# A change to a kernel

A Trainium2 kernel in raw Bass. Each change is traced through the code before it is run; then its result is given, and at the end why.

## The inputs

From the reference program:

~~~python
D_MODEL = 2048
BATCH = 1
SEQ = 256
DEPTH = 2
DEC_BATCH = 8
DEC_SEQ = 8
PAST_LEN = 2048
PAGE_SIZE = 128
N_MIXERS = 2
N_DELTA_LAYERS = (DEPTH + 1) // N_MIXERS
N_POOL_LAYERS = DEPTH // N_MIXERS
EXPAND = 2
D_INNER = EXPAND * D_MODEL
HEAD_DIM = 128
N_QK_HEADS = D_MODEL // HEAD_DIM
N_V_HEADS = D_INNER // HEAD_DIM
QK_DIM = N_QK_HEADS * HEAD_DIM
CONV_WIDTH = 4
CONV_DIM = 2 * QK_DIM + D_INNER
DELTA_IN_DIM = CONV_DIM + D_INNER + 2 * N_V_HEADS
CHUNK = 64
POOL_WINDOWS = (2, 4, 8, 16)
N_POOL_GROUPS = len(POOL_WINDOWS)
POOL_GROUP_DIM = D_INNER // N_POOL_GROUPS
POOL_BUF = max(POOL_WINDOWS) - 1
NORM_EPS = 1e-6
kernel_name = 'hybrid_gated_delta_pool_decoder_step'
_drawn_inputs = setup_inputs
def setup_inputs(seed: int = 0) -> dict:
    key = jax.random.key(seed)
    ks = jax.random.split(key, 20)
    f32 = jnp.float32
    nd, npl = N_DELTA_LAYERS, N_POOL_LAYERS
    dt = jnp.exp(jax.random.uniform(ks[7], (nd, N_V_HEADS), f32, np.log(1e-3), np.log(1e-1)))
    return {
        'x_prompt': jax.random.normal(ks[0], (BATCH, SEQ, D_MODEL), f32),
        'x_sample': jax.random.normal(ks[1], (DEC_BATCH, DEC_SEQ, D_MODEL), f32),
        'state_delta': 0.1 * jax.random.normal(ks[2], (nd, DEC_BATCH, N_V_HEADS, HEAD_DIM, HEAD_DIM), f32),
        'cache_conv': jax.random.normal(ks[3], (nd, DEC_BATCH, CONV_WIDTH - 1, CONV_DIM), f32),
        'cache_pool': jax.random.normal(ks[4], (npl, DEC_BATCH, POOL_BUF, D_INNER), f32),
        'norm_w': 1.0 + 0.02 * jax.random.normal(ks[5], (DEPTH, D_MODEL), f32),
        'final_norm_w': 1.0 + 0.02 * jax.random.normal(ks[6], (D_MODEL,), f32),
        'delta_w_in': jax.random.normal(ks[8], (nd, D_MODEL, DELTA_IN_DIM), f32) * D_MODEL ** -0.5,
        'delta_conv_w': jax.random.normal(ks[9], (nd, CONV_WIDTH, CONV_DIM), f32) * CONV_WIDTH ** -0.5,
        'delta_a_log': jnp.log(jax.random.uniform(ks[10], (nd, N_V_HEADS), f32, 1.0, 16.0)),
        'delta_dt_bias': dt + jnp.log(-jnp.expm1(-dt)),
        'delta_o_norm_w': 1.0 + 0.02 * jax.random.normal(ks[11], (nd, HEAD_DIM), f32),
        'delta_w_out': jax.random.normal(ks[12], (nd, D_INNER, D_MODEL), f32) * D_INNER ** -0.5,
        'pool_w_in': jax.random.normal(ks[13], (npl, D_MODEL, 2 * D_INNER), f32) * D_MODEL ** -0.5,
        'pool_w_group': jax.random.normal(ks[14], (npl, N_POOL_GROUPS, POOL_GROUP_DIM, POOL_GROUP_DIM), f32) * POOL_GROUP_DIM ** -0.5,
        'pool_scale': 1.0 + 0.02 * jax.random.normal(ks[15], (npl, D_INNER), f32),
        'pool_w_out': jax.random.normal(ks[16], (npl, D_INNER, D_MODEL), f32) * D_INNER ** -0.5,
    }
def setup_inputs(seed=0):
    import zlib
    import numpy as np
    out = dict(_drawn_inputs(seed))
    spreads = {}
    factors = {'final_norm_w': 2.789, 'delta_o_norm_w': 4.822, 'pool_scale': 6.801}
    for name, (base, spread) in spreads.items():
        noise = np.random.default_rng([zlib.crc32(name.encode()), seed]).standard_normal(out[name].shape)
        drawn = base * np.exp(spread * noise) if base else spread * noise
        out[name] = __import__('jax').numpy.asarray(drawn.astype(out[name].dtype))
    for name, factor in factors.items():
        out[name] = (out[name] * factor).astype(out[name].dtype)
    return out
~~~

## The kernel

This version passes the check below. Parts that the changes do not touch are left out, as marked.

~~~python
import concourse.bass as bass
from concourse import mybir
P = 128
NPT, NSEQ, SLEN = 256, 8, 8
T = NPT + NSEQ * SLEN
DM, DI = 2048, 4096
KT = DM // P
NH = DM // P
QKV = 2 * DM + DI
TAPS = 4
SW = SLEN + TAPS - 1
S_AT = NPT + TAPS - 1
# ... lines 13 to 23 left out
S_LEVELS = 3
PK = 4
LEAD = 2
# ... lines 27 to 29 left out
HEADS = 4
# ... lines 31 to 38 left out
def build(nc, x_prompt, x_sample, state_delta, cache_conv, cache_pool, norm_w, final_norm_w, delta_w_in,
          delta_conv_w, delta_a_log, delta_dt_bias, delta_o_norm_w, delta_w_out, pool_w_in, pool_w_group,
          pool_scale, pool_w_out, y_prompt, y_sample, new_sd_p, new_cc_p, new_cp_p, new_sd_s, new_cc_s, new_cp_s):
    def place(at, name, shape, dt=F32):
        size = 1 if dt == U8 else 4
        for n in shape:
            size *= n
        t = nc.alloc_sbuf_tensor_at(name, [P] + list(shape), dt, offset=at[0])
        at[0] += (size + 31) // 32 * 32
        return t
    m = [(nc.sbuf_base + 31) // 32 * 32]
    xhi = place(m, "xhi", [KT, T], F32R)
    xlo = place(m, "xlo", [KT, T], F32R)
    wraw = place(m, "wraw", [4, PK * 256])
    whi = place(m, "whi", [4, PK * 256], F32R)
    wlo = place(m, "wlo", [4, PK * 256], F32R)
    branch = place(m, "branch", [2 * KT, T])
    ident = place(m, "ident", [P])
# ... lines 57 to 82 left out
    lmat = place(a, "lmat", [5, P])
    xm = place(a, "xm", [5, P])
    ym = place(a, "ym", [5, P])
    p1 = place(a, "p1", [5, P])
# ... lines 87 to 108 left out
    tri_p = place(g, "tri_p", [P])
    tri_s = place(g, "tri_s", [P])
    blk_s = place(g, "blk_s", [P])
# ... lines 112 to 117 stand in the diff
    ge = place(g, "ge", [3, 32])
    gg = place(g, "gg", [3, 32])
    gcs = place(g, "gcs", [3, 32])
# ... lines 121 to 142 left out
    ps = nc.alloc_psum_tensor("ps", [P, 8, 512], F32)
    D0, D1, D2, D3 = (ps[:, n, :] for n in (4, 5, 6, 7))
# ... lines 145 to 147 left out
    def E(name):
        if name not in sems:
            sems[name] = nc.alloc_semaphore(name)
        return sems[name]
    w_in = delta_w_in[0].rearrange("(k p) c -> p k c", p=P)
# ... lines 153 to 159 left out
    def blocks(v, n):
        return v.rearrange("p (u c) -> p u c", u=n)
# ... lines 162 to 172 left out
    def load(sp, n, slot, halves):
# ... lines 174 to 176 left out
        for dst, src in halves:
            sp.dma_start(dst, src).then_inc(E(f"w_landed{slot}"), 16)
    def one_block(slot, w3, k0, c1):
        dst = wraw[:, slot, :].rearrange("p (k c) -> p k c", k=PK)
        return ((dst[:, 0:2, :], w3[:, k0:k0 + 2, bass.ds(c1, 256)]),
                (dst[:, 2:4, :], w3[:, k0 + 2:k0 + 4, bass.ds(c1, 256)]))
    def split_hi(act, n, slot, width=1024):
        act.wait_ge(E(f"w_landed{slot}"), (n - slot) * 8 + 32)
        if not (isinstance(n, int) and n < 4):
            act.wait_ge(E("w_used"), n - 3)
        nc.scalar.activation(whi[:, slot, 0:width], wraw[:, slot, 0:width], ACT.Copy).then_inc(E("w_hi"), 1)
    def split_lo(dve, n, slot, width=1024):
        dve.wait_ge(E("w_hi"), n + 1)
        nc.vector.tensor_tensor(wlo[:, slot, 0:width], wraw[:, slot, 0:width], whi[:, slot, 0:width].bitcast(F32),
                                ALU.subtract).then_inc(E("w_lo"), 1)
    def k_tile(slot, k_w, hi, lo, k_x, pair, first, last):
        mm = nc.tensor.matmul
        for h in range(2):
            w = slice(256 * k_w + P * h, 256 * k_w + P * h + P)
            o = ps[:, 2 * pair + h, 0:T]
            mm(o, whi[:, slot, w], hi[:, k_x, :], start=first, stop=False)
            mm(o, whi[:, slot, w], lo[:, k_x, :], start=False, stop=False)
            done = mm(o, wlo[:, slot, w], hi[:, k_x, :], start=False, stop=last)
        return done
    sq_tok = convout[:].rearrange("p n c -> p (n c)")[:, 0:768].rearrange("p (m c) -> p m c", m=2)
    with nc.Block() as block:
        @block.sync
        def _(sp):
            def two_blocks(slot, k0, c1, c2):
                dst = wraw[:, slot, :].rearrange("p (k c) -> p k c", k=PK)
                return ((dst[:, :, 0:P], w_in[:, k0:k0 + PK, bass.ds(c1, P)]),
                        (dst[:, :, P:2 * P], w_in[:, k0:k0 + PK, bass.ds(c2, P)]))
# ... lines 209 to 211 left out
            for src, r, n in ((norm_w.rearrange("n (k c) -> (n k) c", c=P), 0, 32),
                              (final_norm_w.rearrange("(k c) -> k c", c=P), 32, 16),
                              (pool_scale[0].rearrange("(k c) -> k c", c=P), 48, 32), (delta_o_norm_w, 80, 1)):
                sp.dma_start(vrow[r:r + n, :], src).then_inc(E("rows_in"), 16)
            for h in range(2):
                sp.dma_start(crow[:, h, :], delta_conv_w[0, 2 * h:2 * h + 2, :].rearrange(
                    "j (n c) -> (j n) c", c=P)).then_inc(E("rows_in"), 16)
# ... lines 219 to 226 stand in the diff
                for n0, n1, c0 in ((0, 1, i * P), (1, 2, i * P + DM), (2, 4, i * 256 + 2 * DM)):
                    sp.dma_start(cc_in[0:24, n0:n1, :].rearrange("p n c -> p (n c)"), cc[:, bass.ds(c0, (n1 - n0) * P)]
                                 ).then_inc(E("cc_landed"), 16)
            def head_piece(i, n, j):
                load(sp, n + j, j % 4, two_blocks(j, PK * j, i * P, i * P + DM) if j < 4 else
                     one_block(j % 4, w_in, PK * (j % 4), i * 256 + (2 * DM if j < 8 else QKV)))
# ... lines 233 to 250 left out
            def cache_store(i):
                sp.wait_ge(E("cc_out"), i + 1)
                s_rows, p_rows = new_cc_s[0].rearrange("b r c -> (b r) c"), new_cc_p[0, 0]
                for n0, n1, c0 in ((0, 1, i * P), (1, 2, i * P + DM), (2, 4, i * 256 + 2 * DM)):
                    v = cc_out[:, n0:n1, :].rearrange("p n c -> p (n c)")
                    sp.dma_start(s_rows[:, bass.ds(c0, (n1 - n0) * P)], v[0:24, :]).then_inc(E("cc_dma"), 16)
                    sp.dma_start(p_rows[:, bass.ds(c0, (n1 - n0) * P)], v[24:27, :]).then_inc(E("cc_dma"), 16)
# ... lines 258 to 305 left out
        def _(pool):
            gp = nc.gpsimd
            for t in (ident, mask_p, tri_p, blk_s):
                gp.memset(t[:], 0.0 if t in (ident, mask_p) else 1.0).then_inc(E("consts"), 1)
            gp.memset(ones[:], 1.0).then_inc(E("consts"), 1)
            gp.memset(minushalf[:], -0.5).then_inc(E("consts"), 1)
            gp.memset(lv[:], 1.0).then_inc(E("consts"), 1)
            gp.memset(seqmask[:], 1.0).then_inc(E("consts"), 1)
# ... lines 314 to 318 left out
            keep_where(ident[:], ident[:], 0, [[-1, P]], 1, 1.0, ALU.not_equal).then_inc(E("ident"), 1)
# ... lines 320 to 326 left out
            pool.wait_ge(E("ident"), 1)
            for h in range(2):
                gp.tensor_copy(shift[:, 64 * h:64 * h + 64], ident[:, 64:P]).then_inc(E("consts"), 1)
            pool.wait_ge(E("consts"), 16)
            for step, (base, pattern, cm) in enumerate(((0, [[-SLEN, NSEQ]], 1), (SLEN - 1, [[SLEN, NSEQ]], -1))):
# ... lines 332 to 344 left out
            gp.tensor_copy(level[:], lv[:]).then_inc(E("c_all"), 1)
            pool.wait_ge(E("x_lo"), KT)
            pool.wait_ge(E("ht_saved"), 16)
            gp.memset(convin[:, :, 0:TAPS - 1], 0.0).then_inc(E("conv_zero"), 1)
# ... lines 349 to 354 stand in the diff
                pool.wait_ge(E("ident"), 1)
                for u in range(5):
                    last = gp.tensor_tensor(xm[:, u, :], ident[:], ones[:], ALU.mult)
                last.then_inc(E("x_init"), 1)
                pool.wait_ge(E("sum_sb"), n)
                gp.tensor_tensor(small[:, 8:14], small[:, 0:6], minushalf[:, 0:6], ALU.pow).then_inc(E("rnorm"), 1)
                pool.wait_ge(E("rnorm"), n)
                pool.wait_ge(E("cur"), n)
                gp.tensor_tensor(small[:, 16:20].rearrange("p (v c) -> p v c", v=2),
                                 small[:, 8:10].rearrange("p (o c) -> p o c", o=1).to_broadcast([P, 2, 2]),
                                 cur[:, EGC:EGC + 4].rearrange("p (v c) -> p v c", v=2), ALU.mult)
                gp.tensor_tensor(small[:, 20:21], small[:, 10:11], cur[:, EGC + 4:EGC + 5], ALU.mult).then_inc(E("rqe"), 1)
                pool.wait_ge(E("dec"), n)
                pool.wait_ge(E("qk_r"), n)
                for v in range(2):
                    gp.tensor_tensor(amat[:, 2 * v:2 * v + 2, :], qk_r[:, 0:2, :], dec[:, 2 * v:2 * v + 2, :], ALU.mult)
                gp.tensor_tensor(amat[:, 4, :], qk_r[:, 2, :], dec[:, 4, :], ALU.mult).then_inc(E("a_mat"), 1)
                pool.wait_ge(E("k_tok"), n)
                gp.tensor_tensor(k_m[:], k_tok[:, 2:3, :].to_broadcast([P, NSEQ, P]), wide(seqmask[:], NSEQ), ALU.mult
# ... lines 374 to 376 left out
                gp.tensor_tensor(sv, sv, wide(cur[:, EGL + 4:EGL + 20], 16), ALU.mult).then_inc(E("s_scaled"), 1)
                pool.wait_ge(E("osum_sb"), n)
                gp.tensor_tensor(small[:, 32:37], small[:, 24:29], minushalf[:, 0:5], ALU.pow).then_inc(E("ro"), 1)
                pool.wait_ge(E("ro"), n)
                gp.tensor_tensor(small[:, 40:41], ones[:, 0:1], ones[:, 0:1], ALU.mult).then_inc(E("pool_round"), 1)
# ... lines 382 to 385 left out
        def _(act):
            sc = nc.scalar
            for k in range(0, KT, 2):
                act.wait_ge(E("tiles_t"), k + 1)
                sc.activation(ht[:, k, :], ps[:, 4 + k % 4, 0:T], ACT.Copy).then_inc(E("even_tiles"), 1)
# ... lines 391 to 393 left out
                sc.activation(sq[:, k % 4, :], ht[:, k, :], ACT.Square).then_inc(E("sq_even"), 1)
            act.wait_ge(E("odd_tiles"), KT // 2)
            act.dma_start(ht_dram, ht[:].rearrange("p k t -> p (k t)")).then_inc(E("ht_saved"), 16)
# ... lines 397 to 403 stand in the diff
            split_hi(act, HEADS, 0)
            split_hi(act, HEADS + 1, 1)
            act.wait_ge(E("gvec_in"), 32)
            sc.activation(gvec[:, 0, :], gvec[:, 0, :], ACT.Exp).then_inc(E("g_act"), 1)
            act.wait_ge(E("graw"), 1)
            sc.activation(gt[:], graw[:, :, 0:32], ACT.Tanh, scale=0.5).then_inc(E("g_act"), 1)
# ... lines 410 to 413 left out
            act.wait_ge(E("g_act"), 4)
            sc.activation(ge[:], ge[:], ACT.Ln, bias=1.0).then_inc(E("g_act"), 1)
            split_hi(act, HEADS + 2, 2)
# ... lines 417 to 427 stand in the diff
                return not isinstance(i, int)
            def qk_evac(i, used):
# ... lines 430 to 432 left out
                sc.activation(convin[:, 0:2, TAPS - 1:S_AT], ps[:, 0:2, 0:NPT], ACT.Copy)
                sc.activation(conv_strips(convin, 0, 2, TAPS - 1, SLEN), toks(ps[:, 0:2, NPT:T]), ACT.Copy
                              ).then_inc(E("qk_evac"), 1)
            def v_evac(i, used):
# ... lines 437 to 439 left out
                sc.activation(convin[:, 2:4, TAPS - 1:S_AT], ps[:, 2:4, 0:NPT], ACT.Copy)
                sc.activation(conv_strips(convin, 2, 4, TAPS - 1, SLEN), toks(ps[:, 2:4, NPT:T]), ACT.Copy
                              ).then_inc(E("v_evac"), 1)
            def z_evac(i, used):
# ... lines 444 to 446 left out
                sc.activation(zraw[:], ps[:, 0:2, 0:T], ACT.Copy).then_inc(E("z_evac"), 1)
            def cc_evac(i):
# ... lines 449 to 451 left out
                sc.activation(conv_strips(convin, 0, 4, 0, TAPS - 1),
                              D0[:, 384:480].rearrange("p (n b r) -> p n b r", n=4, b=NSEQ), ACT.Copy
                              ).then_inc(E("cc_evac"), 1)
            def cc_tail(i):
# ... lines 456 to 459 left out
                sc.activation(tail[:, :, 0:24].rearrange("p n (b r) -> p n b r", b=NSEQ),
                              conv_strips(convin, 0, 4, SLEN, TAPS - 1), ACT.Copy)
                sc.activation(tail[:, :, 24:27], convin[:, :, NPT:NPT + 3], ACT.Copy).then_inc(E("tail"), 1)
            def cc_store(i):
                if loop_of(i):
# ... lines 465 to 470 stand in the diff
                    last = sc.activation(dst[:, 4, :], D1[:, 0:P], ACT.Copy)
                last.then_inc(E(name), 1)
# ... lines 473 to 475 left out
            def delta(n, split, cached, next_decays):
# ... lines 477 to 483 left out
                for q in range(2):
                    sc.activation(samp[:, q, :].rearrange("p (o b s) -> p o b s", o=2, b=NSEQ),
                                  sample_cols(q, q + 1).to_broadcast([P, 2, NSEQ, SLEN]), ACT.Copy)
                sc.activation(samp[:, 2, :].rearrange("p (o b s) -> p o b s", o=2, b=NSEQ), sample_cols(2, 4), ACT.Copy
# ... lines 488 to 490 left out
                for q, bank in ((1, D1), (0, D0)):
# ... lines 492 to 500 left out
                sc.activation(k_t[:], blocks(D3[:, 0:384], 3), ACT.Copy)
                sc.activation(kq_in[:, 0, :], D3[:, 256:320], ACT.Copy)
                sc.activation(kq_in[:, 1, :], samp[:, 0, 0:64], ACT.Copy).then_inc(E("k_t"), 1)
                split(3)
                act.wait_ge(E("xt"), (n - 1) * LEVELS + 1)
                copy_units(ym, "y", True)
                act.wait_ge(E("at_ps"), n)
                sc.activation(a_t[:, 0:4, :], blocks(D2, 4), ACT.Copy)
# ... lines 509 to 515 stand in the diff
                    copy_units(ym, "y", k < S_LEVELS)
                    if k == 2:
                        act.wait_ge(E("ksqs_ps"), n)
                        sc.activation(ksqs[:], blocks(D3[:, 0:256], 2), ACT.Copy).then_inc(E("ksqs"), 1)
                act.wait_ge(E("u0_ps"), n)
                sc.activation(u_m[:], blocks(D1[:, 0:384], 3), ACT.Copy).then_inc(E("u0"), 1)
# ... lines 522 to 526 left out
                sc.activation(s_p[:], blocks(D0[:, 0:256], 2), ACT.Copy).then_inc(E("s0"), 1)
                split(9)
                act.wait_ge(E("u1_ps"), n)
                sc.activation(u_m[:, 0:2, :], blocks(D2[:, 0:256], 2), ACT.Copy).then_inc(E("u1"), 1)
# ... lines 531 to 533 left out
                for u in range(5):
                    sc.activation(p1[:, u, :], o_m[:, u, :], ACT.Square, accum_out=small[:, 48 + u:49 + u]
# ... lines 536 to 538 left out
                sc.activation(small[:, 60:61], ones[:, 0:1], ACT.Copy).then_inc(E("act_round"), 1)
            act.wait_ge(E("x_lo"), KT)
            act.wait_ge(E("ht_saved"), 16)
# ... lines 542 to 548 stand in the diff
            cc_store(0)
            for j in range(10, 12 + LEAD):
                split_hi(act, HEADS + j, j % 4)
            z_evac(0, HEADS + 12)
            act.wait_ge(E("t_exp"), 1)
            decays(1)
            sc.activation(small[:, 61:62], ones[:, 0:1], ACT.Copy).then_inc(E("act_round"), 1)
            with act.Fori(1, NH) as i:
                def split(j, i=i):
                    split_hi(act, i * 12 + (HEADS + LEAD + j), (LEAD + j) % 4)
                    if j == 3:
                        qk_evac(i, i * 12 + (HEADS + 4))
                    if j == 8:
                        v_evac(i, i * 12 + (HEADS + 8))
# ... lines 563 to 566 left out
                z_evac(i, i * 12 + (HEADS + 12))
            delta(NH, lambda j: None, lambda: None, lambda: None)
        @block.vector
        def _(dve):
            v = nc.vector
            for k in range(1, KT, 2):
                dve.wait_ge(E("tiles_t"), k + 1)
                v.tensor_copy(ht[:, k, :], ps[:, 4 + k % 4, 0:T]).then_inc(E("odd_tiles"), 1)
# ... lines 575 to 580 left out
            v.tensor_scalar(vecs[:, V_SCALE:V_O + 1], ps[:, 1, V_SCALE:V_O + 1], 0.5, None, ALU.mult).then_inc(E("vecs"), 1)
            cw = ps[:, 2, 0:256].rearrange("p (t n) -> p t n", t=TAPS)
# ... lines 583 to 589 left out
            v.tensor_scalar(rb[:], ps[:, 0, 0:T], 1.0 / DM, EPS, ALU.mult, ALU.add).then_inc(E("ms"), 1)
# ... lines 591 to 594 left out
            def low_x(k):
                dve.wait_ge(E("x_hi"), k + 1)
                v.tensor_tensor(xlo[:, k, :], sq[:, k % 4, :], xhi[:, k, :].bitcast(F32), ALU.subtract
                                ).then_inc(E("x_lo"), 1)
            for k in range(KT):
                if k >= 4:
                    dve.wait_ge(E("x_lo"), k - 3)
                v.scalar_tensor_tensor(sq[:, k % 4, :], ht[:, k, :], vecs[:, k:k + 1], rb[:], ALU.mult, ALU.mult
# ... lines 603 to 618 stand in the diff
            v.tensor_tensor(gy[:], graw[:, :, 32:64], gvec[:, 1:2, :].to_broadcast([P, 3, 32]), ALU.add).then_inc(E("gy"), 1)
            split_lo(dve, HEADS + 2, 2)
            split_lo(dve, HEADS + 3, 3)
            dve.wait_ge(E("g_act"), 2)
            def put(col0, src):
                v.tensor_copy(table[:, :, col0:col0 + 4].rearrange("p h (v c) -> p h v c", v=2),
                              src[:, 0:2, :].rearrange("p c (h v) -> p h v c", v=2))
                for q in range(2):
                    last = v.tensor_copy(table[64 * q:64 * q + 64, :, col0 + 4],
                                         src[64 * q:64 * q + 64, 2, :].rearrange("p (h v) -> p h v", v=2)[:, :, q])
# ... lines 629 to 639 left out
            split_lo(dve, HEADS + 4, 0)
            split_lo(dve, HEADS + 5, 1)
            v.tensor_scalar(gy[:], gt[:], -0.5, -0.5, ALU.mult, ALU.add)
            v.tensor_scalar(ge[:], gt[:], 0.25, 0.25, ALU.mult, ALU.add).then_inc(E("g_vec"), 1)
# ... lines 644 to 650 stand in the diff
            v.tensor_tensor(gt[:], gl3, gcs[:], ALU.subtract).then_inc(E("g_vec"), 1)
            put(GC, gcs)
            v.tensor_copy(table[:, :, EGL:EGL + 4].rearrange("p h (c v) -> p h c v", v=2),
                          gl3[:, 0:2, :].rearrange("p c (h v) -> p h c v", v=2))
            v.tensor_copy(table[:, :, EGL + 4:EGL + 20].rearrange("p h (b v) -> p h b v", v=2),
                          D3[:, 0:256].rearrange("p (b h v) -> p h b v", b=NSEQ, v=2))
            dve.wait_ge(E("g_vec"), 5)
# ... lines 658 to 665 stand in the diff
            def conv_weights(i):
                v.tensor_copy(cwcur[:], convw[:, bass.ds(i, 1), :, :].rearrange("p h q t -> p (h q) t"))
                v.tensor_copy(gc_next[:], table[:, bass.ds(i, 1), GC:GC + 5].rearrange("p h c -> p (h c)")
# ... lines 669 to 690 left out
            def delta(n, d, split, conv_next, weights_next, decays_next):
# ... lines 692 to 708 left out
                v.tensor_scalar(vb[:, 4, :], D1[:, 384:512], cur[:, HBETA + 4:HBETA + 5], None, ALU.mult).then_inc(E("vb"), 1)
                dve.wait_ge(E("rnorm"), n)
                v.tensor_tensor(k_tok[:], blocks(D1[:, 0:384], 3), wide(small[:, 11:14], 3), ALU.mult).then_inc(E("k_tok"), 1)
# ... lines 712 to 721 left out
                v.tensor_tensor(qk_r[:], blocks(D1[:, 0:384], 3), wide(small[:, 8:11], 3), ALU.mult).then_inc(E("qk_r"), 1)
# ... lines 723 to 725 left out
                v.copy_predicated(xm[:], level[:, 0:1, :].to_broadcast([P, 5, P]), lmat[:]).then_inc(E("x"), 1)
# ... lines 727 to 771 left out
                v.tensor_tensor(o_m[:, 1:4:2, :], blocks(D0[:, 0:256], 2), o_m[:, 1:4:2, :], ALU.add).then_inc(E("o_all"), 1)
                conv_next(1, 0)
                dve.wait_ge(E("s1_ps"), n)
                for q in range(2):
                    last = v.scalar_tensor_tensor(s_p[:, q, :], s_p[:, q, :], cur[:, EGL + 2 + q:EGL + 3 + q],
                                                  D1[:, P * q:P * q + P], ALU.mult, ALU.add)
# ... lines 778 to 796 left out
                dve.wait_ge(E("ot_ps"), n)
                b = branch[:, bass.ds(d * 2, 2), :]
# ... lines 799 to 805 stand in the diff
            for half in range(2):
                for j in range(TAPS):
                    conv(0, half, j)
            decay_exponents(0)
            v.tensor_copy(small[:, 62:63], ones[:, 0:1]).then_inc(E("dve_round"), 1)
            with dve.Fori(1, NH) as i:
                delta(i, i - 1, lambda j, i=i: split_lo(dve, i * 12 + (HEADS + LEAD + j), (LEAD + j) % 4),
# ... lines 813 to 815 left out
        def _(pe):
            mm = nc.tensor.matmul
            tr = nc.tensor.transpose
            def one(out, lhsT, rhs):
                return mm(out, lhsT, rhs, start=True, stop=True)
            pe.wait_ge(E("ident"), 1)
            pe.wait_ge(E("x_in"), 48)
            for k in range(KT):
                if k >= 4:
                    pe.wait_ge(E("odd_tiles" if k % 2 else "even_tiles"), (k - 4) // 2 + 1)
                b = ps[:, 4 + k % 4, :]
                tr(b[:, 0:P], xtok[:, 0, P * k:P * k + P], ident[:])
                tr(b[:, P:2 * P], xtok[:, 1, P * k:P * k + P], ident[:])
                tr(b[:, 2 * P:T], xtok[0:64, 2, P * k:P * k + P], ident[0:64, 0:64]).then_inc(E("tiles_t"), 1)
                if k == 3:
                    pe.wait_ge(E("rows_in"), 96)
                    tr(ps[:, 1, 0:V_O + 1], vrow[0:V_O + 1, :], ident[0:V_O + 1, 0:V_O + 1]).then_inc(E("vecs_ps"), 1)
                    for h in range(2):
                        last = tr(ps[:, 2, P * h:P * h + P], crow[:, h, :], ident[:])
                    last.then_inc(E("vecs_ps"), 1)
                if k >= 3:
# ... lines 837 to 839 left out
                    mm(ps[:, 0, 0:T], ones[:], sq[:, q % 4, :], start=q == 0, stop=False).then_inc(E("sq_used"), 1)
            for q in range(KT - 3, KT):
                pe.wait_ge(E("sq_odd" if q % 2 else "sq_even"), q // 2 + 1)
                mm(ps[:, 0, 0:T], ones[:], sq[:, q % 4, :], start=False, stop=q == KT - 1).then_inc(E("sq_used"), 1)
            for k in range(KT):
# ... lines 845 to 858 stand in the diff
            pe.wait_ge(E("ms"), 1)
            def project(i, at, count):
                for p in range(at, at + count):
                    job, k = p // KT, p % KT
                    n = i * 12 + (HEADS + p // PK)
                    if k == 0 and not isinstance(i, int):
                        pe.wait_ge(E(("z_evac", "v_evac", "qk_evac")[job]), i if job < 2 else i + 1)
                    if k == 0 and isinstance(i, int) and job == 2:
                        pe.wait_ge(E("qk_evac"), 1)
                    if k % PK == 0:
                        pe.wait_ge(E("w_lo"), n + 1)
                    last = k_tile((p // PK) % 4, k % PK, xhi, xlo, k, job % 2, k == 0, k == KT - 1)
                    if k % PK == PK - 1:
                        last.then_inc(E("w_used"), 1)
            def cache_in(i):
                for q in range(4):
                    last = tr(D0[:, 384 + 24 * q:408 + 24 * q], cc_in[0:24, q, :], ident[0:24, 0:24])
                last.then_inc(E("cc_t"), 1)
            def cache_out(i):
                pe.wait_ge(E("tail"), i + 1)
                pe.wait_ge(E("ident"), 1)
                for q in range(4):
                    last = tr(D3[0:27, P * q:P * q + P], tail[:, q, :], ident[:])
                last.then_inc(E("cc_o"), 1)
            pe.wait_ge(E("gtail"), 1)
            pe.wait_ge(E("consts"), 16)
            one(D1[:, 0:64], shift[:], gtail[:]).then_inc(E("g_pe"), 1)
            project(0, 0, 16)
            pe.wait_ge(E("gg"), 1)
            for q in range(3):
                one(D2[:, 32 * q:32 * q + 32], (tri_p if q < 2 else tri_s)[:], gg[:, q, :])
            for q in range(3):
                one(D2[:, 96 + 32 * q:128 + 32 * q], (ones if q < 2 else blk_s)[:], gg[:, q, :])
            one(D3[:, 0:256], ones[0:64, :], gsb[0:64, :, :].rearrange("p b h -> p (b h)")).then_inc(E("g_pe"), 1)
            project(0, 16, 8)
            pe.wait_ge(E("gct"), 1)
            tr(D1[0:80, 0:P], gct[:], ident[:]).then_inc(E("g_pe"), 1)
# ... lines 896 to 905 stand in the diff
            def delta(n, fill, cached_landed, cached_in, cached_out, cached_gone):
                fill(10)
# ... lines 908 to 910 left out
                tr(D0[:, 0:P], silu[:, 0, 0:P], ident[:])
                tr(D0[:, P:2 * P], silu[:, 0, P:2 * P], ident[:])
                tr(D0[:, 2 * P:3 * P], samp[:, 0, :], ident[:])
                cached_in()
                tr(D1[:, 0:P], silu[:, 1, 0:P], ident[:])
                tr(D1[:, P:2 * P], silu[:, 1, P:2 * P], ident[:])
                tr(D1[:, 2 * P:3 * P], samp[:, 1, :], ident[:])
                tr(D1[:, 3 * P:4 * P], samp[:, 2, :], ident[:])
                for u in range(4):
                    last = tr(D2[:, P * u:P * u + P], silu[:, 2 + u // 2, P * (u % 2):P * (u % 2) + P], ident[:])
# ... lines 921 to 923 left out
                for u in range(3):
                    last = tr(D3[:, P * u:P * u + P], k_tok[:, u, :], ident[:])
# ... lines 926 to 929 left out
                for u in range(3):
                    last = one(D0[:, P * u:P * u + P], k_t[:, u, :], k_t[:, u, :])
                last.then_inc(E("kk_ps"), 1)
                pe.wait_ge(E("vb"), n)
                for u in range(3):
                    q = silu[:, 0, P * u:P * u + P] if u < 2 else samp[:, 0, :]
                    last = one(D1[:, P * u:P * u + P], q, k_t[:, u, :])
                last.then_inc(E("qk_ps"), 1)
                fill(3)
                def units(dst0, dst1, lhs, rhs, name, samples):
                    for u in range(5 if samples else 4):
# ... lines 941 to 946 stand in the diff
                        last = tr(o, src[:, u, :], ident[:])
                    last.then_inc(E(name), 1)
                pe.wait_ge(E("x"), (n - 1) * LEVELS + 1)
                turned(D0, D1, xm, "xt", True)
                fill(1)
                pe.wait_ge(E("a_mat"), n)
                turned(D2, D3, amat, "at_ps", True)
# ... lines 954 to 960 stand in the diff
                        pe.wait_ge(E("a_t"), n)
                    units(D2, D3, p1, xm, f"lx{k}", s)
                    fill(2 if k == 1 else 1)
                    pe.wait_ge(E("x"), (n - 1) * LEVELS + (k + 1))
                    turned(D0, D1, xm, "xt", s)
                    if k == 2:
                        pe.wait_ge(E("state_landed"), n * 32)
                        pe.wait_ge(E("x"), (n - 1) * LEVELS + 3)
                        for b in range(NSEQ):
                            if b == NSEQ // 2:
                                fill(1)
                            for q in range(2):
                                o = D3[:, 0:256].rearrange("p (m v b s) -> p m v b s", m=2, v=2, b=NSEQ)[:, :, q, b, :]
                                last = one(o, s_s[:, b, q, :], kq_in[:, :, SLEN * b:SLEN * b + SLEN])
                        last.then_inc(E("ksqs_ps"), 1)
                    if k == 3:
                        pe.wait_ge(E("ksqs"), n)
                        for q in range(2):
                            last = tr(D3[:, 256 + P * q:384 + P * q], ksqs[:, q, :], ident[:])
# ... lines 980 to 992 left out
                one(D0[:, 0:256], k_tok[:, 0, :], ud[:].rearrange("p v c -> p (v c)")).then_inc(E("s0_ps"), 1)
# ... lines 994 to 997 left out
                one(D1[:, 256:512], silu[:, 0, P:2 * P], sp2).then_inc(E("ksqs1"), 1)
# ... lines 999 to 1012 left out
                one(D1[:, 0:256], k_tok[:, 1, :], ud[:].rearrange("p v c -> p (v c)")).then_inc(E("s1_ps"), 1)
# ... lines 1014 to 1030 left out
                one(D2[:, 0:1], ident[:], ones[:, 0:1]).then_inc(E("pe_round"), 1)
# ... lines 1032 to 1052 left out
    def norm_act(act, r, tiles):
        act.wait_ge(E("ms"), r + 1)
        nc.scalar.activation(rb2[:], rb2[:], ACT.Sqrt).then_inc(E("rms"), 1)
        for k in range(tiles):
            act.wait_ge(E("xnorm"), KT * r + k + 1)
            nc.scalar.activation(xhi[:, k, :], xn[:, k % 4, :], ACT.Copy).then_inc(E("x_hi"), 1)
    def norm_scale(dve, r):
        dve.wait_ge(E("ssum"), 10 * r)
        nc.vector.tensor_scalar(rb2[:], D0[:, 0:T], 1.0 / DM, EPS, ALU.mult, ALU.add).then_inc(E("ms"), 1)
# ... lines 1062 to 1067 left out
    def output_projection(first, w3, job0, r):
        last_phase = r == 2
        split_base = 8 * (r - 1)
        with nc.Block() as block:
# ... lines 1072 to 1100 left out
            def _(act):
                sc = nc.scalar
                for half in range(2):
                    for ch in range(4):
# ... lines 1105 to 1107 left out
                        sc.activation(xhi[:, 4 * ch:4 * ch + 4, :], branch[:, k0:k0 + 4, :], ACT.Copy).then_inc(E("b_hi"), 1)
# ... lines 1109 to 1135 left out
            def _(dve):
# ... lines 1137 to 1140 left out
                for half in range(2):
                    for ch in range(4):
                        k0 = KT * half + 4 * ch
                        dve.wait_ge(E("b_hi"), split_base + 4 * half + ch + 1)
                        v.tensor_tensor(xlo[:, 4 * ch:4 * ch + 4, :], branch[:, k0:k0 + 4, :],
                                        xhi[:, 4 * ch:4 * ch + 4, :].bitcast(F32), ALU.subtract).then_inc(E("b_lo"), 1)
                    clipped = last_phase and half == 1
                    def job(i, jb, count, half=half):
# ... lines 1149 to 1155 left out
                        v.tensor_tensor(tiles, ps[:, 2 * jb:2 * jb + 2, 0:T], tiles, ALU.add).then_inc(E(f"free{jb}"), 1)
# ... lines 1157 to 1169 left out
            def _(pe):
                mm = nc.tensor.matmul
                def add_squares(jb, i, stop=False):
                    pe.wait_ge(E("sqp"), i * 2 + (9 * (r - 1) + 1 + jb))
                    mm(D0[:, 0:T], ones[:], sqp[:, 1 - jb, 0, :], start=False, stop=False)
                    mm(D0[:, 0:T], ones[:], sqp[:, 1 - jb, 1, :], start=False, stop=stop).then_inc(E("ssum"), 1)
                pe.wait_ge(E("sqp"), 9 * (r - 1) + 1)
                mm(D0[:, 0:T], ones[:], sqp[:, 1, 0, :], start=True, stop=False).then_inc(E("ssum"), 1)
# ... lines 1178 to 1190 left out
                if last_phase:
                    for k in range(KT):
# ... lines 1193 to 1199 left out
                        nc.tensor.transpose(b[0:64, 2 * P:3 * P], x[:, 2 * P:T], ident[:]).then_inc(E("tiles_t"), 1)
    output_projection(OUT_A, w_out, 0, 1)
    with nc.Block() as block:
# ... lines 1203 to 1227 left out
        def _(pool):
            gp = nc.gpsimd
            gp.memset(ubuf[:, :, 0:PB], 0.0).then_inc(E("pool_zero"), 1)
# ... lines 1231 to 1233 left out
            gp.memset(rcount[:, :, PB:PB + 1], 1.0).then_inc(E("rcount"), 1)
        @block.scalar
        def _(act):
            sc = nc.scalar
            norm_act(act, 1, KT)
            for c, name in enumerate(("ptail", "cp_out")):
                sc.activation(small[:, 8 + c:9 + c], ones[:, 0:1], ACT.Copy).then_inc(E(name), 1)
            for gi in range(NG):
# ... lines 1242 to 1244 left out
                with act.Fori(0, 4) as t:
# ... lines 1246 to 1254 left out
                    sc.activation(pool_strips(ubuf, PB, SLEN), toks(ps[:, 0:2, NPT:T]), ACT.Copy).then_inc(E("free0"), 1)
# ... lines 1256 to 1258 left out
                    sc.activation(ptail[:, :, 64:79], ubuf[:, :, NPT:NPT + PB], ACT.Copy).then_inc(E("ptail"), 1)
# ... lines 1260 to 1263 left out
                    sc.activation(phi[:, bass.ds(t * 2, 2), :], pooled[:], ACT.Copy).then_inc(E("p_hi"), 1)
                    act.wait_ge(E("cp_o"), t + (g4 + 2))
                    act.wait_ge(E("cp_dma"), t * 32 + (32 * g4 + 16))
                    sc.activation(cp_out[0:79, :], D2[0:79, 0:256], ACT.Copy).then_inc(E("cp_out"), 1)
# ... lines 1268 to 1275 left out
                    sc.activation(ztanh[:], ps[:, 2:4, 0:T], ACT.Tanh, scale=0.5).then_inc(E("ztanh"), 1)
# ... lines 1277 to 1279 left out
        def _(dve):
# ... lines 1281 to 1293 left out
            for gi, win in enumerate(WINDOWS):
# ... lines 1295 to 1300 left out
                with dve.Fori(0, 4) as t:
# ... lines 1302 to 1305 left out
                    src, at = ubuf, t * adds + sums_before(gi)
                    for a in range(adds):
                        n = PW - (2 << a) + 1
                        dst = (ws_a, ws_b)[a % 2]
# ... lines 1310 to 1313 left out
                        src = dst
# ... lines 1315 to 1352 left out
        def _(pe):
            for c, name in enumerate(("cp_t", "cp_o")):
                nc.tensor.matmul(D3[:, c:c + 1], ident[:], ones[:, 0:1], start=True, stop=True).then_inc(E(name), 1)
# ... lines 1356 to 1415 left out
~~~

## The check

Each version is built for the chip and then run in the instruction-level simulator with its race detector on. The run must end, and the outputs must be finite and agree with the reference within bounds. A version can fail by a data race, a semaphore race, a deadlock, NaN or inf, wrong values, a read of memory that it has not written, or a refusal by the build. The simulator fills memory that was never written with NaN and refuses most reads of bytes that still belong to an earlier tile.

## Change 1, to the kernel above

~~~diff
--- before.py
+++ after.py
@@ -112,6 +112,7 @@
     shift = place(g, "shift", [P])
     graw = place(g, "graw", [3, 64])
     gtail = place(g, "gtail", [64])
+    gfeat = place(g, "gfeat", [T])
     gvec = place(g, "gvec", [2, 32])
     gt = place(g, "gt", [3, 32])
     gy = place(g, "gy", [3, 32])
@@ -219,8 +220,8 @@
             sp.dma_start(gvec[:, 0, :], delta_a_log[0].partition_broadcast(P)).then_inc(E("gvec_in"), 16)
             sp.dma_start(gvec[:, 1, :], delta_dt_bias[0].partition_broadcast(P)).then_inc(E("gvec_in"), 16)
             for j in range(4):
-                dst = wraw[:, j, 0:256].rearrange("p (k c) -> p k c", k=PK)
-                src = w_in[:, PK * j:PK * j + PK, QKV + DI:QKV + DI + 64]
+                dst = wraw[:, j, 0:512].rearrange("p (k c) -> p k c", k=PK)
+                src = w_in[:, PK * j:PK * j + PK, QKV + DI - 64:QKV + DI + 64]
                 load(sp, j, j, ((dst[:, 0:2, :], src[:, 0:2, :]), (dst[:, 2:4, :], src[:, 2:4, :])))
             def cache_rows(i):
                 cc = cache_conv[0].rearrange("b r c -> (b r) c")
@@ -349,6 +350,7 @@
             for e in ("pe", "act", "dve"):
                 pool.wait_ge(E(f"{e}_round"), 1)
             gp.memset(ud_s[:], 0.0)
+            gp.memset(p1[:], 0.0)
             gp.memset(small[:], 0.0).then_inc(E("pool_round"), 1)
             def delta(n):
                 rounds(pool, n)
@@ -397,7 +399,7 @@
             act.wait_ge(E("ms"), 1)
             sc.activation(rb[:], rb[:], ACT.Sqrt).then_inc(E("rms"), 1)
             for n in range(4):
-                split_hi(act, n, n, 256)
+                split_hi(act, n, n, 512)
             for k in range(KT):
                 act.wait_ge(E("xnorm"), k + 1)
                 sc.activation(xhi[:, k, :], sq[:, k % 4, :], ACT.Copy).then_inc(E("x_hi"), 1)
@@ -417,11 +419,13 @@
             split_hi(act, HEADS + 3, 3)
             split_hi(act, HEADS + 4, 0)
             split_hi(act, HEADS + 5, 1)
+            split_hi(act, HEADS + 6, 2)
             act.wait_ge(E("t_raw"), 1)
             tv = table[:, :, 0:30].rearrange("p h (t u) -> p h t u", u=5)
             sc.activation(tv[:, :, 4, :], tv[:, :, 0, :], ACT.Exp)
             sc.activation(tv[:, :, 5, :], tv[:, :, 5, :], ACT.Exp)
             sc.activation(table[:, :, EGL:EGL + 20], table[:, :, EGL:EGL + 20], ACT.Exp).then_inc(E("t_exp"), 1)
+            split_hi(act, HEADS + 7, 3)
             act.wait_ge(E("gcr"), 1)
             act.dma_start(gc_dram, gcr[0:80, :]).then_inc(E("delta_out"), 16)
             def loop_of(i):
@@ -465,6 +469,8 @@
                     act.wait_ge(E("cc_dma"), i * 96)
                 act.wait_ge(E("cc_o"), i + 1)
                 sc.activation(cc_out[0:27, :, :], blocks(D3[0:27, :], 4), ACT.Copy).then_inc(E("cc_out"), 1)
+            def halves(v, k):
+                return v.rearrange("p (j h b) -> p j h b", h=2, b=1 << k)[:, :, 1, :]
             def copy_units(dst, name, samples):
                 last = sc.activation(dst[:, 0:4, :], blocks(D0, 4), ACT.Copy)
                 if samples:
@@ -509,7 +515,10 @@
                 sc.activation(a_t[:, 4, :], D3[:, 0:P], ACT.Copy).then_inc(E("a_t"), 1)
                 for k in range(1, LEVELS):
                     act.wait_ge(E("lp"), (n - 1) * (LEVELS - 1) + k)
-                    copy_units(p1, "p", k < S_LEVELS)
+                    last = sc.activation(halves(p1[:, 0:4, :].rearrange("p u c -> p (u c)"), k), halves(D0, k), ACT.Copy)
+                    if k < S_LEVELS:
+                        last = sc.activation(halves(p1[:, 4, :], k), halves(D1[:, 0:P], k), ACT.Copy)
+                    last.then_inc(E("p"), 1)
                     if k < 6:
                         split(3 + k)
                     act.wait_ge(E("xt"), (n - 1) * LEVELS + (k + 1))
@@ -542,7 +551,7 @@
             act.wait_ge(E("conv_zero"), 1)
             qk_evac(0, HEADS + 4)
             cc_evac(0)
-            for j in range(6, 10):
+            for j in range(8, 10):
                 split_hi(act, HEADS + j, j % 4)
             v_evac(0, HEADS + 8)
             cc_tail(0)
@@ -603,16 +612,19 @@
                                        ).then_inc(E("xnorm"), 1)
                 if k == 1:
                     for n in range(4):
-                        split_lo(dve, n, n, 256)
+                        split_lo(dve, n, n, 512)
                 if k >= 1:
                     low_x(k - 1)
             low_x(KT - 1)
             split_lo(dve, HEADS, 0)
             split_lo(dve, HEADS + 1, 1)
             dve.wait_ge(E("w_used"), 4)
-            v.tensor_copy(graw[:, 0:2, :], blocks(D0[:, 0:128], 2))
-            v.tensor_copy(gtail[:], D0[:, 128:192]).then_inc(E("gtail"), 1)
+            v.tensor_copy(gfeat[:], ps[:, 3, 0:T]).then_inc(E("gfeat"), 1)
             dve.wait_ge(E("g_pe"), 1)
+            gates = blocks(D0[:, 0:3 * P], 3)[:, :, 64:P]
+            v.tensor_copy(graw[:, 0:2, :], gates[:, 0:2, :])
+            v.tensor_copy(gtail[:], gates[:, 2, :]).then_inc(E("gtail"), 1)
+            dve.wait_ge(E("g_pe"), 2)
             v.tensor_copy(graw[:, 2, :], D1[:, 0:64]).then_inc(E("graw"), 1)
             dve.wait_ge(E("graw"), 1)
             dve.wait_ge(E("gvec_in"), 32)
@@ -644,7 +656,7 @@
             dve.wait_ge(E("g_vec"), 3)
             put(NBETA, gy)
             put(HBETA, ge)
-            dve.wait_ge(E("g_pe"), 2)
+            dve.wait_ge(E("g_pe"), 3)
             gc3, gl3 = blocks(D2[:, 0:96], 3), blocks(D2[:, 96:192], 3)
             v.tensor_copy(gcs[:], gc3).then_inc(E("g_vec"), 1)
             dve.wait_ge(E("g_vec"), 4)
@@ -658,8 +670,10 @@
             put(DEC, gt).then_inc(E("t_raw"), 1)
             dve.wait_ge(E("t_raw"), 1)
             v.tensor_scalar(blocks(gct[:], NH), table[:, :, GC:GC + 5], -1.0, None, ALU.mult).then_inc(E("gct"), 1)
-            dve.wait_ge(E("g_pe"), 3)
+            split_lo(dve, HEADS + 6, 2)
+            dve.wait_ge(E("g_pe"), 4)
             v.tensor_copy(gcr[0:80, :], D1[0:80, 0:P]).then_inc(E("gcr"), 1)
+            split_lo(dve, HEADS + 7, 3)
             dve.wait_ge(E("t_exp"), 1)
             v.tensor_tensor(table[:, :, NBE:NBE + 5], table[:, :, NBETA:NBETA + 5], table[:, :, EGC:EGC + 5], ALU.mult
                             ).then_inc(E("table"), 1)
@@ -799,7 +813,7 @@
                 v.scalar_tensor_tensor(b[:, :, 0:NPT], blocks(D0, 2), vecs[:, V_O:V_O + 1], gate[:, :, 0:NPT], ALU.mult, ALU.mult)
                 v.scalar_tensor_tensor(b[:, :, NPT:T], blocks(D1[:, 0:P], 2), vecs[:, V_O:V_O + 1], gate[:, :, NPT:T],
                                        ALU.mult, ALU.mult).then_inc(E("dve_round"), 1)
-            for j in range(6, 12 + LEAD):
+            for j in range(8, 12 + LEAD):
                 split_lo(dve, HEADS + j, j % 4)
             dve.wait_ge(E("table"), 1)
             conv_weights(0)
@@ -845,14 +859,16 @@
                 if k % 4 == 0:
                     pe.wait_ge(E("w_lo"), k // 4 + 1)
                 pe.wait_ge(E("x_lo"), k + 1)
-                for q, c0 in enumerate((0, P, T - P)):
-                    w = slice(64 * (k % 4), 64 * (k % 4) + 64)
-                    o = D0[:, 64 * q:64 * q + 64]
-                    mm(o, xhi[:, k, c0:c0 + P], whi[:, k // 4, w], start=k == 0 and q == 0, stop=False, skip_group_check=True)
-                    mm(o, xhi[:, k, c0:c0 + P], wlo[:, k // 4, w], start=False, stop=False, skip_group_check=True)
-                    last = mm(o, xlo[:, k, c0:c0 + P], whi[:, k // 4, w], start=False, stop=k == KT - 1, skip_group_check=True)
+                w, o = slice(P * (k % 4), P * (k % 4) + P), ps[:, 3, 0:T]
+                mm(o, whi[:, k // 4, w], xhi[:, k, :], start=k == 0, stop=False)
+                mm(o, whi[:, k // 4, w], xlo[:, k, :], start=False, stop=False)
+                last = mm(o, wlo[:, k // 4, w], xhi[:, k, :], start=False, stop=k == KT - 1)
                 if k % 4 == 3:
                     last.then_inc(E("w_used"), 1)
+            pe.wait_ge(E("gfeat"), 1)
+            for q, c0 in enumerate((0, P, T - P)):
+                last = tr(D0[:, P * q:P * q + P], gfeat[:, c0:c0 + P], ident[:])
+            last.then_inc(E("g_pe"), 1)
             pe.wait_ge(E("w_used"), 4)
             pe.wait_ge(E("vecs"), 1)
             pe.wait_ge(E("convw"), 1)
@@ -896,10 +912,10 @@
             pe.wait_ge(E("t_raw"), 1)
             pe.wait_ge(E("cc_landed"), 48)
             cache_in(0)
-            project(0, 24, 16)
+            project(0, 24, 12)
             pe.wait_ge(E("cc_evac"), 1)
             cache_out(0)
-            project(0, 40, 8)
+            project(0, 36, 12)
             pe.wait_ge(E("gcr"), 1)
             pe.wait_ge(E("cc_out"), 1)
             one(D2[:, 0:1], ident[:], ones[:, 0:1]).then_inc(E("pe_round"), 1)
@@ -941,6 +957,8 @@
                         o = dst0[:, P * u:P * u + P] if u < 4 else dst1[:, 0:P]
                         last = one(o, lhs[:, u, :], rhs[:, u, :])
                     last.then_inc(E(name), 1)
+                def upper(v, k):
+                    return v.rearrange("p (j h b) -> p j h b", h=2, b=1 << k)[:, :, 1, :]
                 def turned(dst0, dst1, src, name, samples):
                     for u in range(5 if samples else 4):
                         o = dst0[:, P * u:P * u + P] if u < 4 else dst1[:, 0:P]
@@ -954,7 +972,10 @@
                 for k in range(1, LEVELS):
                     s = k < S_LEVELS
                     pe.wait_ge(E("y"), (n - 1) * LEVELS + k)
-                    units(D0, D1, lmat, ym, "lp", s)
+                    for u in range(5 if s else 4):
+                        o = D0[:, P * u:P * u + P] if u < 4 else D1[:, 0:P]
+                        last = one(upper(o, k), lmat[:, u, :], upper(ym[:, u, :], k))
+                    last.then_inc(E("lp"), 1)
                     fill(1)
                     pe.wait_ge(E("p"), (n - 1) * (LEVELS - 1) + k)
                     if k == 1:
~~~

### Trace

1. Hunks in order.
- `gfeat`: new SBUF tensor [T], 320 × 4 = 1280 bytes per partition, in region g.
- Gate weight load: width 64 to 128 columns, source `QKV + DI - 64` to `QKV + DI + 64`, wraw slots 0..3.
- Pool: `gp.memset(p1[:], 0.0)` before `pool_round`.
- Act: gate `split_hi` width 512; n=10 and n=11 moved ahead; later loop `range(8, 10)`.
- Act: new `halves`; p1 copied only in its upper half-blocks from D0 and D1.
- DVE: gate `split_lo` width 512; reads bank 3 into gfeat; reads graw and gtail from D0; `g_pe` waits renumbered 1..4; n=10, 11 moved ahead; loop from 8.
- PE: gate product into bank 3, three transposes into D0, one more `g_pe`; projections 12+12 instead of 16+8; `upper`; half-width lp product.

2. Gate load geometry. DELTA_IN_DIM = 8192 + 4096 + 64 = 12352. The source is columns 12224..12351, in bounds. One slot holds 4 × 128 = 512 floats, and `dst = wraw[:, j, 0:512]` matches. PE takes `slice(P * (k % 4), P * (k % 4) + P)`; k=0 gives 0..127, k=7 gives 384..511 of slot 1, k=15 gives 384..511 of slot 3. Splits cover 512. Two DMAs per slot give 32, which equals `(n - slot) * 8 + 32` for n = slot.

3. Gate product. With whi stationary and xhi moving, the output is feature × token, 128 × 320, 1280 bytes in one bank. The three terms are hi·hi, hi·lo, lo·hi, as before. One accumulation group occupies bank 3, opened at k=0 and stopped at k=15. Features 64..127 are the old 64 gate columns. Is bank 3 busy? The printed earlier work uses bank 0 (squares), bank 1 (vrow), bank 2 (crow) and banks 4..7 (tiles). The left-out DVE lines 583 to 589 cannot be seen, but the view they follow is `ps[:, 2, 0:256]`. Pair 1 is first written at p=16, behind `gtail`.

4. Evacuation and transposes. DVE waits `w_used` 4, incremented at k=15's last matmul, then copies bank 3 and increments `gfeat`. PE waits `gfeat` 1, so no two engines meet in bank 3. The transposes use tokens 0..127, 128..255, 192..319 into D0 columns 0..383. DVE waits `g_pe` 1. `blocks(D0[:, 0:3 * P], 3)[:, :, 64:P]` is [P, 3, 64]: token rows, gate columns, the old content. The tail keeps tokens 256..319 on partitions 64..127, which `shift` expects. D0's previous readers are the tile evacuations, done before the normalised x that PE waited for through `x_lo`. PE's next D0 write, `cache_in`, follows `t_raw`, later in DVE order than the gtail copy.

5. `g_pe` count. PE increments: transposes 1, shift product 2, cumulative sums 3, gct transpose 4. DVE waits 1, 2, 3, 4 at D0, D1, D2/D3, D1. Increment 2 needs `gtail`, issued after DVE's wait on 1; increment 3 needs `gg`, which depends on graw through the gates; increment 4 needs `gct`. Each wait has one meeting increment. No printed Act or pool line waits `g_pe`.

6. Could moving n=10 and 11 deadlock? `w_used` is n+1 after piece n. Act n=10 waits 7, so n=6, p=8..11; n=11 waits 8, so p=12..15. Both lie in `project(0, 0, 16)`, which needs w_lo 5..8. DVE supplies n=4, 5 before graw and n=6, 7 after gy, and Act supplies their high parts before n=10. DVE's `split_lo` n=10 stands after `gct` was signalled; Act's n=10 stands before its `t_raw` wait and needs only `w_used` and `w_landed`. Act's n=11 follows `t_exp`, whose `t_raw` was signalled earlier, and DVE's n=11 stands before its wait on `t_exp`. No cycle. Each of n=4..18 appears once, ascending, in both engines, so `w_hi` and `w_lo` counts hold. The sync engine's load order is partly left out (lines 258 to 305); the printed `load` calls show no dependence on the gates.

7. Regrouped projection. `project(0, 24, 12)` covers p=24..35, n=10, 11, 12. At p=32 PE waits `qk_evac` 1; Act's qk_evac needs `w_used` 8 and `conv_zero`, both free of later PE work. n=12 needs Act's j=8, which follows cc_evac, whose transposes precede this project. PE then waits `tail`: Act does j=8 (`w_used` 9), j=9 (10), v_evac (`w_used` 12, p=28..31 finished), cc_tail. Then PE signals `cc_o`, Act's cc_store passes, and j=10 waits `w_used` 11, long reached. PE p=36..47 needs n=13, 14, 15. n=13 was j=9; n=14, 15 follow cc_store. It closes.

8. The triangular inverse. `one(o, lhsT, rhs)` makes lmat.T @ ym with ym = xm.T, hence (xm·lmat).T. Then lx = p1.T @ xm = xm·lmat·xm. Column c of p1 affects only row c of lx. Which rows does level k keep? amat is formed from q.T @ k, rows being queries, times dec, so the stored orientation is lower; level 0 copies lmat into xm under a mask, so lmat and xm share it. A lower merge of blocks of size 2^k keeps rows of the second half, exactly h=1 in `(j h b)`. k=1 keeps columns 2, 3, 6, 7...; k=3 keeps 8..15, 24..31...; k=6 keeps 64..127. The lines forming lmat and consuming lx (712 to 771) are partly left out. The old lx also held unwanted nonzero rows, so the consumer has to mask.

9. Flattening the four units for Act: 512 / 2^(k+1) groups; 128 is a multiple of 2^(k+1) for k ≤ 6, so no group straddles a unit. PE writes the same D0 columns per unit that Act reads. The sample unit uses D1 for k=1, 2 on both sides. Both operands have equal shapes [P, j, b], at most 256 fp32 per partition; unit matmul output is 64 columns.

10. Is p1's other half ever unwritten? lx reads all of p1. In round 1, `gp.memset(p1[:], 0.0)` supplies zeros; `pool_round` hangs on the next memset. Per the Trainium skill's GPSIMD page, a core starts its next share only after finishing the last, and completion needs all cores, so the increment covers p1. Later rounds hold earlier levels or `ACT.Square` results, finite, and landing only in unkept rows. The memset waits on pe, act and dve round 1, `x_lo` and `ht_saved`, so overlaid prologue buffers are finished. Act's round 1 writes to p1 need `pool_round`; its wait lies in left-out lines 477 to 483, the same place that must guard small.

11. Hazards on D0 inside a level: Act copies ym and increments `y`; PE waits it, then writes lp; Act reads and increments `p`; PE waits `p` before the lx product into D2/D3 and before `turned` into D0. Replaced copies keep exactly one `p` increment per level, six per round. Closed.

12. Space: gfeat adds 1280 bytes, and the total cannot be formed from the printed lines; growth is small.

13. Weighing. No fault found. The riskiest new access is lx's full read of a half-written p1, closed by the pool memset in round 1 and by the lower-triangular mask for values. Residual risk is region g's end, the sync engine's unseen waits and the unseen lx consumer. The forecast is a pass.

Verdict before the run: it passes the check (chance of passing: 85 in 100).

### Result

The version passed the check.

## Why change 1 passed

A near version read memory that it had not written, or went out of bounds:

~~~text
RuntimeError: Attempt to read data for sbuf tensor p1_83 (id: 40) accessed memory that's potentially conflicting with
  - sq_99 (line 46, 
~~~

From that version to this one:

~~~diff
--- before.py
+++ after.py
@@ -351,4 +351,5 @@
                 pool.wait_ge(E(f"{e}_round"), 1)
             gp.memset(ud_s[:], 0.0)
+            gp.memset(p1[:], 0.0)
             gp.memset(small[:], 0.0).then_inc(E("pool_round"), 1)
             def delta(n):
~~~

The product that follows, `units(D2, D3, p1, xm, f"lx{k}", s)`, still reads every column of each `p1` unit, but Act now writes only the `h=1` half-blocks: at k=1 columns 2, 3, 6, 7 and so on. `gp.memset(p1[:], 0.0)` supplies the rest in the first round. It stands before the `small` memset that increments `pool_round`; the skill's GPSIMD page has each core finish its share before starting the next instruction, and completion takes all eight cores, so that increment covers `p1` too.

The near version differs by that memset alone. Its message names a read of `p1_83` that conflicts with `sq_99`: the untouched half-blocks still held bytes of the earlier `sq`, which shares their address. Before the change `copy_units(p1, "p", ...)` wrote whole units ahead of each read, which protected them.

Values hold because column c of `p1` reaches only row c of the lx result. For a lower-triangular merge only second-half rows matter, and those columns are fresh at each level. Stale or zero columns give rows that the masked update must drop; its lines are not printed, so the pass supports this. Later rounds find finite leftovers of earlier levels and of `ACT.Square`. A chip run is not run.

The trace in hindsight. The forecast was right. Step 10 decided it: it asked who writes the other half of `p1` and closed on the pool memset, which the near run confirms. Step 6's count, "Each of n=4..18 appears once", takes in the loop: the straight-line code ends at `HEADS + 13`, n=17, and 18 is the first index of the loop's `split`; the deadlock argument stands. Step 8 inferred the lower orientation and the consumer's mask from left-out lines; step 10 placed Act's `pool_round` wait in left-out lines; step 11's "six per round" needs the unprinted `LEVELS`; step 3 could not see all early bank use, and step 6 not all loads. The pass settles these doubts, and the space of step 12, for the simulator.

To carry over. When a copy is narrowed to part of a buffer that later matmuls still read whole, check who writes the remaining bytes before the first read, above all where the buffer overlays an earlier tensor, and whether stale values there reach only results that are dropped.
